# A change to a kernel

A Trainium2 kernel in raw Bass. Each change is traced through the code before it is run; then its result is given, and at the end why.

## The inputs

From the reference program:

~~~python
D_MODEL = 1024
BATCH = 1
SEQ = 512
DEPTH = 1
DEC_BATCH = 1
DEC_SEQ = 512
PAST_LEN = 128
HEAD_DIM = 64
MIX_WIDTH = D_MODEL
A_WIDTH = MIX_WIDTH // 2
B_WIDTH = MIX_WIDTH - A_WIDTH
A_HEADS = A_WIDTH // HEAD_DIM
A_KV_HEADS = A_HEADS // 4
A_GROUP = A_HEADS // A_KV_HEADS
B_HEADS = B_WIDTH // HEAD_DIM
Q_BLOCK = 128
GRID_W = 64
WIN_ROWS = 8
WIN_COLS = 16
ROPE_THETA = 10000.0
ROPE_AXIS_DIM = HEAD_DIM // 2
D_FF = 4 * D_MODEL
EPS = 1e-6
IN_COLS = A_WIDTH + 2 * A_KV_HEADS * HEAD_DIM + 3 * B_WIDTH
kernel_name = "hybrid_gqa_axialrope_natten_encoder"
_drawn_inputs = setup_inputs
def setup_inputs(seed: int = 0) -> dict:
    key = jax.random.key(seed)
    ks = jax.random.split(key, 16)
    f32 = jnp.float32
    def gain(k, shape):
        return (1.0 + 0.02 * jax.random.normal(k, shape)).astype(f32)
    def weight(k, shape, fan_in):
        return (jax.random.normal(k, shape) * fan_in ** -0.5).astype(f32)
    return {
        "x_prompt": jax.random.normal(ks[0], (BATCH, SEQ, D_MODEL), f32),
        "x_sample": jax.random.normal(ks[1], (DEC_BATCH, DEC_SEQ, D_MODEL), f32),
        "norm_attn_g": gain(ks[2], (DEPTH, D_MODEL)),
        "w_in": weight(ks[3], (DEPTH, D_MODEL, IN_COLS), D_MODEL),
        "q_norm_g": gain(ks[4], (DEPTH, HEAD_DIM)),
        "k_norm_g": gain(ks[5], (DEPTH, HEAD_DIM)),
        "nat_rel_bias": (0.1 * jax.random.normal(ks[6], (DEPTH, B_HEADS, 2 * WIN_ROWS - 1, 2 * WIN_COLS - 1))).astype(f32),
        "out_norm_a_g": gain(ks[7], (DEPTH, A_WIDTH)),
        "out_norm_b_g": gain(ks[8], (DEPTH, B_WIDTH)),
        "w_out": weight(ks[9], (DEPTH, MIX_WIDTH, D_MODEL), MIX_WIDTH),
        "norm_mlp_g": gain(ks[10], (DEPTH, D_MODEL)),
        "w_up": weight(ks[11], (DEPTH, D_MODEL, D_FF), D_MODEL),
        "w_down": weight(ks[12], (DEPTH, D_FF, D_MODEL), D_FF),
        "final_norm_g": gain(ks[13], (D_MODEL,)),
    }
def setup_inputs(seed=0):
    import zlib
    import numpy as np
    out = dict(_drawn_inputs(seed))
    spreads = {}
    factors = {'q_norm_g': 5.538,
     'k_norm_g': 4.674,
     'out_norm_a_g': 5.317,
     'out_norm_b_g': 5.513,
     'norm_mlp_g': 3.856,
     'final_norm_g': 2.729}
    for name, (base, spread) in spreads.items():
        noise = np.random.default_rng([zlib.crc32(name.encode()), seed]).standard_normal(out[name].shape)
        drawn = base * np.exp(spread * noise) if base else spread * noise
        out[name] = __import__('jax').numpy.asarray(drawn.astype(out[name].dtype))
    for name, factor in factors.items():
        out[name] = (out[name] * factor).astype(out[name].dtype)
    return out
~~~

## The kernel

This version passes the check below. Parts that the changes do not touch are left out, as marked.

~~~python
from contextlib import ExitStack
import numpy as np
import concourse.bass as bass
from concourse import mybir
F32 = mybir.dt.float32
F32R = mybir.dt.float32r
ALU = mybir.AluOpType
ACT = mybir.ActivationFunctionType
AX_X = mybir.AxisListType.X
P = 128
D = 1024
SEQ = 512
NB = 2
TOK = NB * SEQ
NT = TOK // P
TPB = NT // NB
DT = D // P
HD = 64
AH, KVH, BH = 8, 2, 8
# ... lines 20 to 28 left out
KB0, VB0 = QB0 + BH * HD, QB0 + 2 * BH * HD
# ... lines 30 to 32 left out
TMW = TVB + BH // 2 * A_VW
# ... lines 34 to 47 left out
NA, NBS = NB * AH * TPB, NB * BH * TPB
A_ORDER = [0, 4, 1, 5, 2, 6, 3, 7]
A_HEADS = [(b, h) for b in range(NB) for h in A_ORDER]
B_HEADS = [(b, h) for b in range(NB) for h in range(BH)]
PAIRS = NB * AH // 2
PAIR_SLOTS = 3
HD_SLOTS = 3
STK_SLOTS = 3
# ... lines 56 to 74 left out
def a_out_bank(head):
    return OB_BANK if head == NB * AH - 1 else OA_BANK
# ... lines 77 to 86 left out
def b_at(s, lag=0):
    return s - lag if 0 <= s - lag < NBS else None
# ... lines 89 to 100 left out
FM_BANKS = [4 * b + j for j in range(4) for b in range(NB)]
# ... lines 102 to 110 left out
] + [
    Block("out", "w_out", half * PC, PC, (b,), [(4 * (2 * b + half) + j) % OUT_BANKS for j in range(4)],
          {(0, 0): (1, 1), (1, 0): (2, 0)}.get((b, half)), 3 if b == 0 else 1)
    for b in range(NB) for half in range(2)
# ... lines 115 to 121 left out
PIECE_DOWN = PIECE_UP + NB * DT
# ... lines 123 to 149 left out
UP_BANK = {0: 4, 1: 6, 3: 0, 2: 4, 4: 4, 5: 0, 6: 4}
UP_FRESH = (0, 1, 3)
ROLES = {0: "11", 1: "21", 2: "11", 3: "sum", 4: "12", 5: "22", 6: "21"}
SUMS = {3: 0, 4: 2, 2: 4, 6: 6}
def down_base(c):
    return PIECE_DOWN + 2 * PER_DOWN * c
def up_base(c):
    return down_base(c) - PER_DOWN
def down_piece(c, v, kt):
    return down_base(c) + 2 * place(c, v) + kt
def seven_piece(c, v, kt):
    return up_base(c) + 2 * UP_AT[v] + kt
def seven_done(c, v, j):
    return 2 * VERS * (c - SEVEN) + 2 * UP_AT[v] + j + 1
def copy_no(c, v, j):
    return 6 * (c - SEVEN) + 2 * {0: 0, 3: 1, 2: 2}[v] + j
def phase_of(c, up):
    return 2 * c - 1 if up else 2 * c
def piece_of(c, up, v, kt):
    return seven_piece(c, v, kt) if up else down_piece(c, v, kt)
def sum_no(ph, v, kt):
    return 6 * ph + 2 * (ph // 2) + SUMS[v] + kt
def add_no(c, v, t):
    if c == NCHUNK - 1 and v in (4, 6):
        return TPB * (VERS * c + 5) + LAST_TAIL.index((v, t))
    return TPB * (VERS * c + place(c, v)) + t
def sum_added(c, v, t):
    return TPB * (VERS * c + 5) + t if c == NCHUNK - 1 and v == 4 else add_no(c, v, t)
def bank_added(c, bank):
    return add_no(c, 6 if bank < 4 else 5, bank % 4) + 1
def full_down(c, v, t):
    return add_no(c, v, t) + 1
FULL_BEFORE = [sum(len(x.banks) - 1 for x in BLOCKS[:i]) for i in range(len(BLOCKS) + 1)]
FULL_DOWN = FULL_BEFORE[-1]
NORM_BANKS = {(1, 0): [0, 1, 2, 3], (1, 1): [6, 7],
              (2, 0): [6, 7], (2, 1): [4, 5, 6, 7]}
HSUM_AT = 3 * DT + 4 + 1
def shape_constants():
    t = np.arange(SEQ)
    col, row = t // GH, t % GH
    half = HD // 4
    freqs = (10000.0 ** (-np.arange(half, dtype=np.float32) / np.float32(half))).astype(np.float32)
    cos = np.zeros((SEQ, 2, 2, half), np.float32)
    sin = np.zeros((SEQ, 2, 2, half), np.float32)
    for axis, pos in enumerate((row, col)):
        ang = (pos.astype(np.float32)[:, None] * freqs[None, :]).astype(np.float32)
        cos[:, axis, 0] = cos[:, axis, 1] = np.cos(ang.astype(np.float64))
        sin[:, axis, 0] = -np.sin(ang.astype(np.float64))
        sin[:, axis, 1] = np.sin(ang.astype(np.float64))
    rope = np.stack([cos.reshape(TPB, P, HD), sin.reshape(TPB, P, HD)], 0)
    rope = np.ascontiguousarray(rope.transpose(2, 0, 1, 3)).reshape(P, 2 * TPB * HD)
    mask = np.full((P, 3, NZ, GH), MASKED, np.float32)
    b = np.arange(P) // GH
    for v, tile in enumerate((0, 1, TPB - 1)):
        qc = tile * COLS_PER_TILE + b
        cs = np.clip(qc - WC // 2, 0, GW - WC)
        for z in range(NZ):
            kc = tile * COLS_PER_TILE - WC // 2 + z
            mask[(kc >= cs) & (kc < cs + WC), v, z, :] = 0.0
    return rope, mask.reshape(P, 3 * NZ * GH), np.eye(P, dtype=np.float32)
def encoder_program(nc, xs_in, xTs_in, w_in, bias_tab, w_gains, norm_mlp_gain, final_gain, qk_gains, w_out, w_up, w_down,
                    rope_c, mask_c, ident_c, ys_out, rstd_line):
    with ExitStack() as ctx:
        def sb(name, shape, dt=F32, where=ctx):
            return where.enter_context(nc.sbuf_tensor(name, shape, dt))
        def sem(name):
            return ctx.enter_context(nc.semaphore(name))
        ident = sb("ident", [P, P])
        space = ExitStack()
        turn1_0 = sb("turn1_0", [P, PC], F32, space)
        space.close()
        turnB = sb("turnB", [P, PTB_SLOTS, KW])
        space = ExitStack()
        turn0 = sb("turn0", [P, 2, PC], F32, space)
        space.close()
        k_lo1_1 = sb("k_lo1_1", [P, KVH, SEQ], F32R)
        w_gain = sb("w_gain", [P, 2, DT])
        stat = sb("stat", [P, 4, NT, 2])
        half_ms = sb("half_ms", [P, NT])
        rms = sb("rms", [P, 4, NT, 2])
# ... lines 230 to 236 stand in the diff
        space.close()
        space = ExitStack()
        s4_hi = sb("s4_hi", [P, 4, SEQ], F32R, space)
        space.close()
        w_raw = sb("w_raw", [P, RAW_SLOTS, PC])
        w_hi = sb("w_hi", [P, W_SLOTS, PC], F32R)
        w_lo = sb("w_lo", [P, W_SLOTS, PC], F32R)
        w_pad = sb("w_pad", [P, 32])
        space = ExitStack()
        sqf = sb("sqf", [P, 4, 2, SEQ], F32, space)
        raw11 = sb("raw11", [P, 2, PC], F32, space)
        raw22 = sb("raw22", [P, 2, PC], F32, space)
        space.close()
        biasm = sb("biasm", [P, 3, BH, KW])
        space = ExitStack()
        turn1_1 = sb("turn1_1", [P, PC], F32, space)
        turn2 = sb("turn2", [P, 2, PC], F32, space)
        s2_hi = sb("s2_hi", [P, 4, SEQ], F32R, space)
        s2_lo = sb("s2_lo", [P, 4, SEQ], F32R, space)
        uv_hi = sb("uv_hi", [P, UV_SLOTS, 2, SEQ], F32R, space)
        uv_lo = sb("uv_lo", [P, UV_SLOTS, 2, SEQ], F32R, space)
        s3_hi = sb("s3_hi", [P, 4, SEQ], F32R, space)
        s3_lo = sb("s3_lo", [P, 4, SEQ], F32R, space)
        s4_lo = sb("s4_lo", [P, 4, SEQ], F32R, space)
        space.close()
        space = ExitStack()
        below_sums = sb("below_sums", [P, 3 * PC + 4 * SEQ], F32, space)
        s2_sum = sb("s2_sum", [P, 4, SEQ], F32, space)
        above_s2 = sb("above_s2", [P, 4 * SEQ], F32, space)
        h12 = sb("h12", [P, 4, SEQ], F32, space)
        above_h12 = sb("above_h12", [P, 4 * SEQ], F32, space)
        s1_sum = sb("s1_sum", [P, 4, SEQ], F32, space)
        s3_sum = sb("s3_sum", [P, 4, SEQ], F32, space)
        s4_sum = sb("s4_sum", [P, 4, SEQ], F32, space)
        space.close()
        space = ExitStack()
        below_gain = sb("below_gain", [P, 3 * PC], F32, space)
        out_gain = sb("out_gain", [P, D], F32, space)
        space.close()
        space = ExitStack()
        sB = sb("sB", [P, SB_SLOTS, KW], F32, space)
        probB = sb("probB", [P, PROB_SLOTS, KW], F32, space)
        space.close()
        rope = sb("rope", [P, 2, TPB, HD])
        tab = sb("tab", [P, 4, TPB, HD])
        space = ExitStack()
        rt = sb("rt", [P, 3, QKW], F32, space)
        space.close()
        space = ExitStack()
        stg = sb("stg", [P, 4, SEQ], F32R, space)
        space.close()
        xn = sb("xn", [P, 2, D])
        pj = sb("pj", [P, NT, TMW])
        qkg = sb("qkg", [P, 4, HD])
        hss = sb("hss", [P, NT, AH + KVH])
        negmax = sb("negmax", [P, 2, NA])
        pinv = sb("pinv", [P, NB * (AH + BH), TPB])
# ... lines 294 to 299 stand in the diff
        mask = sb("mask", [P, 3, NZ * GH], F32, space)
        bias_raw = sb("bias_raw", [P, BH, GH * NZ], F32, space)
        space.close()
        space = ExitStack()
        qkb_1 = sb("qkb_1", [P, 2 * BH * HD // P, SEQ], F32, space)
        qkb_0 = sb("qkb_0", [P, 2 * BH * HD // P, SEQ], F32, space)
        space.close()
        space = ExitStack()
        xr_low = sb("xr_low", [P, TPB, D], F32, space)
        turnA_1 = sb("turnA_1", [P, PTA_SLOTS, SEQ], F32, space)
        space.close()
        xr = sb("xr", [P, NT, D])
        space = ExitStack()
        turnA_0 = sb("turnA_0", [P, PTA_SLOTS, SEQ], F32, space)
        vsh_0 = sb("vsh_0", [P, 3, BH // 2 * A_VW], F32, space)
        sqj = sb("sqj", [P, TPB, PC], F32, space)
        sqj_pad = sb("sqj_pad", [P, 2 * DT * SEQ - PTA_SLOTS * SEQ - 3 * (BH // 2) * A_VW - TPB * PC], F32, space)
        k_hh_0 = sb("k_hh_0", [P, KVH, SEQ], F32R, space)
        k_lo1_0 = sb("k_lo1_0", [P, KVH, SEQ], F32R, space)
        q_hl = sb("q_hl", [P, PAIR_SLOTS, 2, SEQ], F32R, space)
        q_hd = sb("q_hd", [P, HD_SLOTS, SEQ], F32R, space)
        stk0 = sb("stk0", [P, 3, SEQ], F32R, space)
        space.close()
        space = ExitStack()
        yo = sb("yo", [P, NT, D], F32, space)
        junk = sb("junk", [P, NT, 2, PC], F32, space)
        space.close()
        hT = [sb(f"hT_{b}", [P, 2, DT, SEQ], F32R) for b in range(NB)]
        turnA, vsh, qkb = (turnA_0, turnA_1), (vsh_0, vsh_1), (qkb_0, qkb_1)
        k_hh, k_lo1 = (k_hh_0, k_hh_1), (k_lo1_0, k_lo1_1)
        ps = [ctx.enter_context(nc.psum_tensor(f"ps{i}", [P, PC], F32)) for i in range(8)]
        xg_ready = sem("xg_ready")
        half_ready = sem("half_ready")
        prep_turned = sem("prep_turned")
        prep_hi = sem("prep_hi")
        prep_lo = sem("prep_lo")
        k_landed = [sem(f"k_landed{b}") for b in range(NB)]
        hd_landed = [sem(f"hd_landed{n}") for n in range(HD_SLOTS)]
        ones_ready = sem("ones_ready")
        line_landed = sem("line_landed")
        row_landed = sem("row_landed")
        stg_ready = sem("stg_ready")
        stk_landed = [sem(f"stk_landed{n}") for n in range(STK_SLOTS)]
        x_left = [sem(f"x_left{t}") for t in range(NT)]
        x_right = [sem(f"x_right{t}") for t in range(NT)]
        w_landed = [sem(f"w_landed{s}") for s in range(RAW_SLOTS)]
        const_landed = sem("const_landed")
        all_ones = sem("all_ones")
        xT_landed = [sem(f"xT_landed{k}") for k in range(DT)]
        pool_landed = sem("pool_landed")
        gain_landed = sem("gain_landed")
        mlp_gain_landed = sem("mlp_gain_landed")
        h_copied = sem("h_copied")
        h_summed = sem("h_summed")
        hs_hi = sem("hs_hi")
        hs_lo = sem("hs_lo")
        seven_full = sem("seven_full")
        blocks_made = sem("blocks_made")
        banks_copied = sem("banks_copied")
        t4_done = sem("t4_done")
        vsh_rest = sem("vsh_rest")
        vsh_landed = [sem(f"vsh_landed{b}") for b in range(NB)]
        xr_landed = [sem(f"xr_landed{b}") for b in range(NB)]
        y_stored = sem("y_stored")
        yrms_ready = sem("yrms_ready")
        yrstd_ready = sem("yrstd_ready")
        y_scaled = sem("y_scaled")
        hi_split = sem("hi_split")
        lo_split = sem("lo_split")
        w_used = sem("w_used")
        bank_full = sem("bank_full")
        act_evac = sem("act_evac")
        dve_evac = sem("dve_evac")
        sumsq = sem("sumsq")
        rms_ready = sem("rms_ready")
        rstd_ready = sem("rstd_ready")
        eps_ready = sem("eps_ready")
        hrms_ready = sem("hrms_ready")
        xn_ready = sem("xn_ready")
        xT_ready = sem("xT_ready")
# ... lines 380 to 392 left out
        sB_done = sem("sB_done")
# ... lines 394 to 410 left out
        uv_hi_ready = sem("uv_hi_ready")
        uv_lo_ready = sem("uv_lo_ready")
        c_added = sem("c_added")
        u_hi_ready = sem("u_hi_ready")
        u_lo_ready = sem("u_lo_ready")
        early_out = [sem(f"early_out{b}") for b in range(NB)]
        late_out = sem("late_out")
        block = ctx.enter_context(nc.Block())
        def over(ap, axis, n):
            shape = list(ap.shape)
            return ap.unsqueeze(axis).to_broadcast(shape[:axis] + [n] + shape[axis:])
        def tok_rows(dram, t):
            rows = dram.rearrange("(r c) d -> c r d", r=GH)
            c0 = (t % TPB) * COLS_PER_TILE
            return rows[c0:c0 + COLS_PER_TILE, :, :]
        def w_piece(n):
            blk, d = BLOCKS[n // DT], n % DT
            dram = {"w_in": w_in, "w_out": w_out, "w_up": w_up}[blk.weight]
            return dram[d * P:(d + 1) * P, blk.col0:blk.col0 + blk.width], blk.width
        def free_slot(eng, n):
            m = n - W_SLOTS
            if m < 0:
                return
            if m < PIECE_DOWN:
                eng.wait_ge(w_used, m + 1)
                return
            c = (m - PIECE_DOWN + PER_DOWN) // (2 * PER_DOWN)
            k = m - up_base(c)
            if m >= down_base(c):
                eng.wait_ge(down_full, 4 * (VERS * c + (m - down_base(c)) // 2 + 1))
            else:
                eng.wait_ge(seven_full, 2 * VERS * (c - SEVEN) + 2 * (k // 2 + 1))
        def up_part(w, slot, kt):
            return w[:, slot, kt * UC:(kt + 1) * UC]
        def raw_block(role, ph, kt):
            if role in ("11", "22"):
                return (raw11 if role == "11" else raw22)[:, kt, :]
            n = ({"12": 0, "21": 1, "sum": 2}[role] - ph) % 3
            return (turn1_0, turn1_1)[kt][:, :] if n == 1 else (turn0 if n == 0 else turn2)[:, kt, :]
        def weight(c, up, v, kt):
            return raw_block(ROLES[v], phase_of(c, up), kt)
        def wait_weight(eng, c, up, v, kt):
            ph = phase_of(c, up)
            if v in (0, 1, 5):
                eng.wait_ge(b_landed[{0: 0, 1: 2, 5: 3}[v]], 32 * (ph + 1))
            elif v == 6 and not up:
                eng.wait_ge(t4_done, 2 * c + kt + 1)
            else:
                eng.wait_ge(t_done, sum_no(ph, v, kt) + 1)
        def operand(name):
            return {"A11": (hT[0][:, 0, 0:4], hT[0][:, 1, 0:4]), "A12": (hT[0][:, 0, 4:8], hT[0][:, 1, 4:8]),
                    "S1": (hT[1][:, 0, 0:4], hT[1][:, 1, 0:4]), "A21": (hT[1][:, 0, 0:4], hT[1][:, 1, 0:4]),
                    "A22": (hT[1][:, 0, 4:8], hT[1][:, 1, 4:8]), "S2": (s2_hi, s2_lo), "S3": (s3_hi, s3_lo),
                    "S4": (s4_hi, s4_lo)}[name]
        def h_part(name, part, kt):
            return operand(name)[part][:, kt, :]
        def h_f32(name, part, kt):
            return operand(name)[part][:, kt, :].bitcast(F32)
        def u_source(name, kt):
            return sqf[:, {"A11": 0, "S2": 0, "A12": 1, "S4": 1, "S1": 2, "S3": 2, "A22": 3}[name], kt, :]
        def split_waits_raw(eng, n):
            eng.wait_ge(w_landed[n % RAW_SLOTS], (n // RAW_SLOTS + 1) * 16)
        def wait_bank(eng, full_before, pos, nbanks, last_piece):
            if pos < nbanks - 1:
                eng.wait_ge(bank_full, full_before + (pos + 1))
            else:
                eng.wait_ge(w_used, last_piece + 1)
        ACT0, DVE0 = 12, 28
        DVE1 = DVE0 + 2 * NT
        def half_of(t, late):
            return slice(PC, D) if late == (t < TPB) else slice(0, PC)
        LAST_SQUARES = [(t, late) for late in (False, True) for t in range(TPB)] + [
            (4, False), (5, False), (4, True), (6, False), (7, False), (5, True), (6, True), (7, True)]
        STORE_ORDER = [(0, True), (1, True), (0, False), (1, False), (2, True), (3, True), (2, False), (4, True),
                       (4, False), (3, False), (5, True), (5, False), (6, True), (6, False), (7, True), (7, False)]
        def late_square_no(t):
            return SQ0[3] + LAST_SQUARES.index((t, True))
        def early_square_no(t):
            return SQ0[3] + LAST_SQUARES.index((t, False))
        def added_of(t, late):
# ... lines 491 to 497 stand in the diff
        def _(sp):
            def load_x(t, dst, landed):
                sp.dma_start(dst, tok_rows(xs_in[t // TPB], t)).then_inc(landed, 16)
            def load_x_half(t, h):
                cols = slice(h * PC, (h + 1) * PC)
                sp.dma_start(pj[:, t, cols], tok_rows(xs_in[t // TPB], t)[:, :, cols]).then_inc((x_left, x_right)[h][t], 16)
            def load_piece(n, src, width):
                if n >= RAW_SLOTS:
                    sp.wait_ge(lo_split, n - RAW_SLOTS + 1)
                sp.dma_start(w_raw[:, n % RAW_SLOTS, 0:width], src).then_inc(w_landed[n % RAW_SLOTS], 16)
            def load_pieces(n0, n1):
                for n in range(n0, n1):
                    src, width = w_piece(n)
                    load_piece(n, src, width)
            def load_xT(b, k):
                if b:
                    sp.wait_ge(hT_lo_ready, k + 1)
                sp.dma_start(qkb_0[:, k, :], xTs_in[b][k * P:(k + 1) * P, :]).then_inc(xT_landed[k], 16)
            def load_x_tile(t):
                load_x_half(t, 0)
                load_x_half(t, 1)
            def write_line(t0, t1):
                sp.wait_ge(rstd_ready, t1)
                for t in range(t0, t1):
                    sp.dma_start(rstd_line[0:1, t * P:(t + 1) * P].rearrange("o q -> q o"), rstd[:, 0, t, 0:1]).then_inc(
                        line_landed, 16)
            load_xT(0, 0)
            sp.dma_start(w_gain[:, :, :].rearrange("p m d -> p (m d)"), w_gains).then_inc(gain_landed, 16)
            load_pieces(0, 1)
            for k in range(1, DT):
                load_xT(0, k)
                load_pieces(k, k + 1)
            for t in range(TPB // 2):
                load_x_tile(t)
            for k in range(6):
                load_xT(1, k)
                load_pieces(DT + k, DT + k + 1)
                if k == 0:
                    for t in range(TPB // 2, TPB):
                        load_x_tile(t)
            load_x_tile(4)
            load_xT(1, 6)
            load_pieces(DT + 6, DT + 7)
            load_x_tile(5)
            load_xT(1, 7)
            load_pieces(DT + 7, 2 * DT)
            load_x_tile(6)
            load_x_tile(7)
            load_pieces(2 * DT, 2 * DT + 3)
            sp.dma_start(rope[:, :, :, :].rearrange("p a t d -> p (a t d)"), rope_c).then_inc(pool_landed, 16)
            sp.dma_start(qkg[:, :, :].rearrange("p a d -> p (a d)"),
                         qk_gains[0:1, :].to_broadcast([P, 4 * HD])).then_inc(pool_landed, 16)
            sp.dma_start(mask[:, :, :].rearrange("p v z -> p (v z)"), mask_c).then_inc(pool_landed, 16)
            for h in range(BH):
                src = bass.AP(bias_tab.tensor, h * BLEN, [[1, COLS_PER_TILE], [BROW, GH], [1, GH * NZ]])
                sp.dma_start(bias_raw[:, h, :], src).then_inc(pool_landed, 16)
                if h < DT - 3:
                    load_pieces(2 * DT + 3 + h, 2 * DT + 4 + h)
                if h == 0:
                    write_line(0, TPB)
            sp.dma_start(ident[:, :], ident_c).then_inc(const_landed, 16)
            load_pieces(3 * NT, 3 * NT + 3)
            write_line(TPB, NT)
            load_pieces(3 * NT + 3, 3 * NT + 6)
            sp.wait_ge(line_landed, 16 * NT)
            sp.dma_start(rstd_row[:, :, :].rearrange("p b q -> p (b q)"),
                         rstd_line[0:1, :].to_broadcast([P, TOK])).then_inc(row_landed, 16)
            load_pieces(3 * NT + 6, PIECE_OUT)
            def load_stack(head):
                sp.wait_ge(stg_ready, head // 2 + 1)
                if head >= STK_SLOTS:
                    sp.wait_ge(sB_done, TPB * (head - STK_SLOTS + 1))
                rows = slice(head % 2 * HD, (head % 2 + 1) * HD)
                landed = stk_landed[head % STK_SLOTS]
                for part, dst in enumerate((slice(0, HD), slice(HD, P))):
                    sp.dma_start(stk_at(head)[dst, 0, :].bitcast(F32), stg[rows, part, :].bitcast(F32)).then_inc(landed, 16)
                    sp.dma_start(stk_at(head)[dst, 1:3, :].bitcast(F32), stg[rows, 2:4, :].bitcast(F32)).then_inc(landed, 16)
            top, bottom = slice(0, HD), slice(HD, P)
            def copy_k(b):
                sp.wait_ge(prep_hi, PREP_NO["K", b] + 1)
                k = k_hh[b]
                sp.dma_start(k[bottom, 0, :].bitcast(F32), k[top, 0, :].bitcast(F32)).then_inc(k_landed[b], 16)
                sp.dma_start(k[top, 1, :].bitcast(F32), k[bottom, 1, :].bitcast(F32)).then_inc(k_landed[b], 16)
            def copy_q(head):
                sp.wait_ge(prep_hi, PREP_NO["Q", head // 2] + 1)
                if head >= HD_SLOTS:
                    sp.wait_ge(st_done, TPB * (head - HD_SLOTS + 1))
                rows = (top, bottom)[head % 2]
                sp.dma_start(q_hd[rows, head % HD_SLOTS, :].bitcast(F32),
                             q_hl[rows, (head // 2) % PAIR_SLOTS, head % 2, :].bitcast(F32)).then_inc(
                                 hd_landed[head % HD_SLOTS], 16)
            def load_vsh(b, c0, c1, landed):
                t0 = b * TPB
                sp.dma_start(vsh[b][0:64, :, c0:c1], pj[64:P, t0:t0 + 3, TVB + c0:TVB + c1]).then_inc(landed, 16)
# ... lines 592 to 602 stand in the diff
            sp.wait_ge(rope_done, NT)
# ... lines 604 to 610 stand in the diff
                        copy_q(head)
                if s == PREPS[PREP_NO["K", 1]][0] + 3:
                    copy_k(1)
                if s == 6:
                    load_vsh(1, 0, TMW - TVB, vsh_landed[1])
# ... lines 616 to 623 stand in the diff
            for t in range(TPB, NT):
                load_pieces(PIECE_OUT + 2 * t - TPB, PIECE_OUT + 2 * t - TPB + 2)
                load_x(t, xr[:, t, :], xr_landed[1])
            load_pieces(PIECE_OUT + 2 * NT - TPB, PIECE_UP)
            def load_down(c, n):
                r0, c0 = c * FC + (n // 2) * UC, (n % 2) * PC
                for kt in range(2):
                    sp.dma_start(raw_block(("11", "12", "21", "22")[n], phase_of(c, False), kt),
                                 w_down[r0 + kt * P:r0 + (kt + 1) * P, c0:c0 + PC]).then_inc(b_landed[n], 16)
            def load_seven(c, n):
                c0 = c * FC + (n % 2) * UC
                for kt in range(2):
                    r0 = (n // 2) * 4 * P + kt * 2 * P
                    dst = raw_block(("11", "12", "21", "22")[n], phase_of(c, True), kt)
                    sp.dma_start(dst.rearrange("p (k c) -> p k c", k=2), w_up[r0:r0 + 2 * P, c0:c0 + UC].rearrange(
                        "(k p) c -> p k c", p=P)).then_inc(b_landed[n], 16)
            def wait_raw(n, c, up):
                sp.wait_ge(lo_split, piece_of(c, up, {1: 3, 0: 2, 2: 4, 3: 5}[n], 1) + 1)
                if n == 0:
                    if up:
                        sp.wait_ge(t_done, sum_no(phase_of(c, up), 6, 1) + 1)
                    else:
                        sp.wait_ge(t4_done, 2 * (c + 1))
            sp.wait_ge(yA_written, NB * AH)
            sp.wait_ge(yB_written, NB * BH)
            for n in (0, 1, 3, 2):
                load_down(0, n)
            load_pieces(PIECE_UP, PIECE_DOWN)
            for c in range(SEVEN, S_CH):
                for n in (1, 0, 2, 3):
                    wait_raw(n, c - 1, False)
                    load_seven(c, n)
                for n in (1, 0, 2, 3):
                    wait_raw(n, c, True)
                    load_down(c, n)
            sp.wait_ge(seven_full, 2 * VERS * (S_CH - SEVEN))
            sp.dma_start(out_gain[:, :], final_gain.to_broadcast([P, D])).then_inc(gain_landed, 16)
            for t, late in STORE_ORDER:
                if late:
                    sp.wait_ge(late_out, t + 1)
                else:
                    sp.wait_ge(early_out[t // TPB], t % TPB + 1)
                cols = half_of(t, late)
                sp.dma_start(tok_rows(ys_out[t // TPB], t)[:, :, cols], yo[:, t, cols]).then_inc(y_stored, 16)
            sp.wait_ge(y_stored, 16 * len(STORE_ORDER))
        def norm_no(m, t):
            return m * NT + t - (TPB if m else 0)
        def y_part(t, j):
            if j == 0:
                return pj[:, t, 0:D // 2].rearrange("p (g c) -> p g c", c=2 * HD)
            return pj[:, t, TVB:TMW].rearrange("p (g c) -> p g c", c=A_VW)[:, :, 1:1 + 2 * HD]
        def norm_src(m, t):
            if m == 0:
                return [(pj[:, t, 0:D], 0, D)]
            if m == 1:
                return [(pj[:, t, 0:D // 2].rearrange("p (g c) -> p g c", c=2 * HD), 0, D // 2),
                        (pj[:, t, TVB:TMW].rearrange("p (g c) -> p g c", c=A_VW)[:, :, 1:1 + 2 * HD], D // 2, D)]
            return [(xr[:, t, :], 0, D)]
        def norm_dst(m, t, c0, c1):
            dst = xn[:, t % 2, c0:c1]
            return dst.rearrange("p (g c) -> p g c", c=2 * HD) if m == 1 else dst
        SQ0 = [0, NT, 3 * NT, 4 * NT]
        def norm_src_wait(eng, m, t):
            if m == 0:
                eng.wait_ge(x_left[t], 16)
                eng.wait_ge(x_right[t], 16)
            elif m == 1:
                eng.wait_ge(yA_written, AH * (t // TPB + 1))
                eng.wait_ge(yB_written, BH * (t // TPB + 1))
            else:
                eng.wait_ge(dve_evac, DVE0 + NT * (t // TPB) + TPB + t % TPB + 1)
        def act_square(act, m, t):
            norm_src_wait(act, m, t)
            if m * NT + t >= 2:
                act.wait_ge(xT_ready, 2 * ((m - 1) * NT + t - 1))
            parts = norm_src(m, t)
            for g, (src, c0, c1) in enumerate(parts):
                nc.scalar.activation(norm_dst(m, t, c0, c1), src, ACT.Square,
                                     accum_out=stat[:, m, t, g:g + 1]).then_inc(sumsq, 1)
            n = len(parts)
# ... lines 704 to 842 left out
        def _(pe):
# ... lines 844 to 889 left out
            def run_block(i, bank_wait, also=None):
# ... lines 891 to 893 left out
                for k in range(DT - 2 if paired else DT):
# ... lines 895 to 898 left out
                    if i < NB:
# ... lines 900 to 941 left out
            def turn_prep(n):
                what, m = PREPS[n][1]
                b = m if what == "K" else m // (PAIRS // NB)
                c0 = TKA if what == "K" else (m % (PAIRS // NB)) * P
# ... lines 946 to 986 left out
            def score_b(n):
                q = n % TPB
                head = n // TPB
                if q == 0:
                    pe.wait_ge(stk_landed[head % STK_SLOTS], 64 * (head // STK_SLOTS + 1))
# ... lines 992 to 997 left out
                mm.then_inc(sB_done, 1)
# ... lines 999 to 1009 left out
            def values_a(u):
# ... lines 1011 to 1013 left out
                if u == NA - TPB:
                    pe.wait_ge(yB_written, NB * BH)
# ... lines 1016 to 1070 left out
            def out_wait(i):
                def wait(pos, bank):
                    if i in (0, 2):
                        wait_turned(1, (i // 2) * TPB + pos)
                    if i == 0 and BLOCKS[N_PJ].banks[pos] == OB_BANK:
                        pe.wait_ge(yA_written, NB * AH)
# ... lines 1077 to 1163 left out
        def _(act):
# ... lines 1165 to 1330 left out
            def run_blocks(i0, i1, at_end):
                for i in range(i0, i1):
                    for k in range(DT):
# ... lines 1334 to 1337 left out
                        if i < NB:
# ... lines 1339 to 1375 left out
            def exp_a(u):
# ... lines 1377 to 1381 left out
                if u == TPB * AH:
                    act.wait_ge(stg_ready, PAIRS // NB)
# ... lines 1384 to 1395 left out
            def y_square(i):
                t, j = i // 2, i % 2
                if i == 0:
                    act.wait_ge(yA_written, AH)
                    act.wait_ge(yB_written, BH)
# ... lines 1401 to 1465 left out
        def _(dve):
# ... lines 1467 to 1727 left out
            def bias_max(n):
                (b, h), q = B_HEADS[n // TPB], n % TPB
                dve.wait_ge(sB_done, n + 1)
# ... lines 1731 to 1738 left out
            def run_blocks(i0, i1, at_end):
                for i in range(i0, i1):
                    for k in range(DT):
# ... lines 1742 to 1750 left out
                        if i < NB:
# ... lines 1752 to 1873 left out
        def _(pool):
# ... lines 1875 to 1886 left out
            pool.wait_ge(pool_landed, 16 * (3 + BH))
            for v, (w0, z0, n) in enumerate(B_VALID):
                for h in range(BH):
# ... lines 1890 to 1927 left out
            def stage(pair):
                b, j = pair // (PAIRS // NB), pair % (PAIRS // NB)
# ... lines 1930 to 1932 left out
                else:
                    for head in (2 * pair - 2, 2 * pair - 1):
                        pool.wait_ge(stk_landed[head % STK_SLOTS], 64 * (head // STK_SLOTS + 1))
                q, k = qkb[b][:, j, :], qkb[b][:, BH * HD // P + j, :]
# ... lines 1937 to 2009 left out
def kernel(**inputs):
# ... lines 2011 to 2021 left out
    bias = np.asarray(inputs["nat_rel_bias"])[0, :, ::-1, ::-1].reshape(BH, -1)
# ... lines 2023 to 2043 left out
~~~

## The check

Each version is built for the chip and then run in the instruction-level simulator with its race detector on. The run must end, and the outputs must be finite and agree with the reference within bounds. A version can fail by a data race, a semaphore race, a deadlock, NaN or inf, wrong values, a read of memory that it has not written, or a refusal by the build. The simulator fills memory that was never written with NaN and refuses most reads of bytes that still belong to an earlier tile.

## Change 1, to the kernel above

~~~diff
--- before.py
+++ after.py
@@ -230,7 +230,8 @@
         rstd = sb("rstd", [P, 4, NT, 2])
         eps = sb("eps", [P, 1])
         space = ExitStack()
-        stk12 = sb("stk12", [P, STK_SLOTS - 1, 3, SEQ], F32R, space)
+        stk2 = sb("stk2", [P, 3, SEQ], F32R, space)
+        below_k = sb("below_k", [P, 3 * SEQ], F32, space)
         k_hh_1 = sb("k_hh_1", [P, KVH, SEQ], F32R, space)
         gap = sb("gap", [P, PC], F32, space)
         vsh_1 = sb("vsh_1", [P, 3, BH // 2 * A_VW], F32, space)
@@ -294,6 +295,9 @@
         rstd_row = sb("rstd_row", [P, NB, SEQ])
         ones = sb("ones", [P, P])
         row_pad = sb("row_pad", [P, 864 - SEQ - P])
+        space = ExitStack()
+        stk1 = sb("stk1", [P, 3, SEQ], F32R, space)
+        space.close()
         mlp_gain = sb("mlp_gain", [P, D])
         gain_pad = sb("gain_pad", [P, 1024])
         space = ExitStack()
@@ -491,7 +495,7 @@
             v = (5 if t < TPB else 6) if late else (1 if t < TPB else 4)
             return sum_added(NCHUNK - 1, v, t % TPB) + 1
         def stk_at(head):
-            return stk0 if head % STK_SLOTS == 0 else stk12[:, head % STK_SLOTS - 1, :, :]
+            return (stk0, stk1, stk2)[head % STK_SLOTS]
         def copy_slot(head):
             return max(PREPS[PREP_NO["Q", head // 2]][0] + 3, TPB * (head - HD_SLOTS) + A0 + LAG_S + TPB + 1)
         @block.sync
@@ -592,11 +596,12 @@
                 sp.dma_start(vsh[b][64:P, :, c0:c1], pj[0:64, t0 + 1:t0 + 4, TVB + c0:TVB + c1]).then_inc(landed, 16)
             sp.wait_ge(w_used, PIECE_OUT - DT)
             load_stack(0)
+            load_stack(1)
             copy_k(0)
             copy_q(0)
             copy_q(1)
             sp.wait_ge(lo_split, PIECE_OUT)
-            load_stack(1)
+            load_stack(2)
             sp.wait_ge(w_used, PIECE_OUT)
             sp.wait_ge(act_evac, ACT0)
             sp.wait_ge(dve_evac, DVE0)
@@ -604,7 +609,7 @@
             load_vsh(0, 0, A_VW, vsh_landed[0])
             load_vsh(0, A_VW, TMW - TVB, vsh_rest)
             for s in range(NBS):
-                if s % TPB == 0 and s // TPB + 2 < NB * BH:
+                if s and s % TPB == 0 and s // TPB + 2 < NB * BH:
                     load_stack(s // TPB + 2)
                 for head in range(2, NB * AH):
                     if s == copy_slot(head):
@@ -616,8 +621,8 @@
             sp.wait_ge(stg_ready, PAIRS)
             for t in range(TPB):
                 load_x(t, xr[:, t, :], xr_landed[0])
+            sp.wait_ge(sB_done, NBS)
             sp.dma_start(mlp_gain[:, :], norm_mlp_gain.to_broadcast([P, D])).then_inc(mlp_gain_landed, 16)
-            sp.wait_ge(sB_done, NBS)
             load_pieces(PIECE_OUT, PIECE_OUT + RAW_SLOTS)
             sp.wait_ge(vA_done, NA)
             sp.wait_ge(st_done, NA)
~~~

### Trace

1. Hunks in order.
- Hunk 1: `stk12` becomes `stk2` plus `below_k`, at the head of the space that holds `k_hh_1`, `gap`, `vsh_1`.
- Hunk 2: a new space holds `stk1`, over the start of `mlp_gain`.
- Hunk 3: `stk_at` picks from `(stk0, stk1, stk2)`.
- Hunk 4: `load_stack(1)` moves up beside `load_stack(0)`; `load_stack(2)` takes its former place.
- Hunk 5: the loop skips its load at s = 0.
- Hunk 6: `sB_done` is waited for before the `mlp_gain` DMA instead of after it.

2. Layout of hunk 1. `stk12` was 2·3·512·4 = 12288 bytes per partition. `stk2` is 6144 and `below_k` 3·512·4 = 6144, so `k_hh_1` stays at offset 12288. `stk2` has the bytes of the former `stk12[:, 0]`. No printed line uses `below_k`. Shape `[P, 3, SEQ]` suits `stk_at(head)[dst, 0, :]` and `[dst, 1:3, :]`.

3. Does `stk1` fit, and who else uses its bytes? It needs 6144; `mlp_gain` is 4096 and `gain_pad` 4096, 8192 together, so it ends before `mask`, `bias_raw`, `qkb_1` and `xr`. The spaces that begin after `biasm` and may reach this far hold MLP sums and operands. Their work on these bytes follows the out block, whose weights are loaded only after `sp.wait_ge(sB_done, NBS)`. `rt` is 3·640·4 = 7680 bytes if QKW is the 640 query and key columns; `stg` is 8192 and so is `xn`, so neither passes `xn`. No printed early writer touches these bytes.

4. Is all of `stk1` written before its read? `load_stack(1)` issues four DMAs, on partitions 0:64 and 64:128, row 0 and rows 1:3 each. That raises `stk_landed[1]` by 64, and `score_b` waits `64 * (head // STK_SLOTS + 1)` = 64 for head 1. The Trainium skill's DMA page says the full increment means all data has landed; this is a full count over all four.

5. Can `load_stack(1)` run early? It waits `stg_ready` 1, as head 0 does, and reads the other 64 rows of the same staged pair. Its target no longer overlays weight buffers, so the `lo_split` wait is not needed for it. Stage 1 waits for heads 0 and 1 on `stk_landed`, so `stg` is not overwritten before both copies land.

6. Is the new target of `load_stack(2)` free? Before, head 1 wrote exactly these bytes after `sp.wait_ge(lo_split, PIECE_OUT)`. Head 2 now follows that same wait, so the last raw weight reads those bytes could meet are ordered in the same way. The later `load_pieces(PIECE_OUT, ...)` still follows `sB_done >= NBS`.

7. Does head 2 block the queue? It waits `stg_ready` 2, so stage 1 must finish. Stage 1 waits for heads 0 and 1, both issued earlier; `copy_k(0)`, `copy_q(0)` and `copy_q(1)` also precede it. What now comes later is `load_vsh(0, ...)`. A deadlock would follow if stage 1 sat behind Pool work that depends on `vsh_landed`. The Pool order and lines 1930 to 1932 are left out, so this cannot be closed outright; no printed line makes staging depend on `vsh`.

8. Can stage 1 now start too early and overwrite `rt` or `xn` through `stg`? Stage 0 already writes all of `stg`, so those users must be done, or ordered, by then. No printed line shows a user returning between the stages, though the hidden lines hold that order.

9. Loop trips. s = 0 skips; s = 4 loads head 3 into `stk0` after `sB_done` 4; s = 8 loads head 4 into `stk1` after `sB_done` 8, when heads 0 and 1 are scored; s = 52 loads head 15 after `sB_done` 52. Heads 0 to 15 each load once. Head 3 waits `stg_ready` 2, so Pool has passed its wait for head 0 before the next increments; head 4 waits `stg_ready` 3, after stage 1 consumed head 1. Head 5 also waits `stg_ready` 3, after stage 2 waited for head 2. The semaphore phases stay separate.

10. Hunk 6. The `mlp_gain` DMA overwrites `stk1` bytes. `sB_done >= 64` means that every score matmul, head 13 (the last in slot 1) included, has completed, so the write is ordered. The out pieces already waited on the same value, so a consumer after the out block cannot deadlock. The printed part shows no earlier consumer.

11. Forecast: a pass. The riskiest new access is the `mlp_gain` write over `stk1`, closed by the moved `sp.wait_ge(sB_done, NBS)`. The residual doubt is a hang at `load_stack(2)` if the unseen Pool order puts stage 1 behind work needing `vsh`; a hidden user of the `gain_pad` bytes ranks below that.

Verdict before the run: it passes the check (chance of passing: 77 in 100).

### Result

The version passed the check.

## Why change 1 passed

A near version failed with a data race:

~~~text
RaceCondition: I-235: this dma_start's destination overlaps its source; nothing orders one packet's write against another packet's read of the same bytes (measured torn on trn2 when they ride different engines)
~~~

From that version to this one:

~~~diff
--- before.py
+++ after.py
@@ -287,7 +287,4 @@
         stg = sb("stg", [P, 4, SEQ], F32R, space)
         space.close()
-        space = ExitStack()
-        stk1 = sb("stk1", [P, 3, SEQ], F32R, space)
-        space.close()
         xn = sb("xn", [P, 2, D])
         pj = sb("pj", [P, NT, TMW])
@@ -299,4 +296,7 @@
         ones = sb("ones", [P, P])
         row_pad = sb("row_pad", [P, 864 - SEQ - P])
+        space = ExitStack()
+        stk1 = sb("stk1", [P, 3, SEQ], F32R, space)
+        space.close()
         mlp_gain = sb("mlp_gain", [P, D])
         gain_pad = sb("gain_pad", [P, 1024])
@@ -622,6 +622,6 @@
             for t in range(TPB):
                 load_x(t, xr[:, t, :], xr_landed[0])
+            sp.wait_ge(sB_done, NBS)
             sp.dma_start(mlp_gain[:, :], norm_mlp_gain.to_broadcast([P, D])).then_inc(mlp_gain_landed, 16)
-            sp.wait_ge(sB_done, NBS)
             load_pieces(PIECE_OUT, PIECE_OUT + RAW_SLOTS)
             sp.wait_ge(vA_done, NA)
~~~

The risky choice is where `stk1` lives. `load_stack` copies `stg` into `stk_at(head)`, so the slot must not share bytes with `stg`. In this version `stk1` opens after `row_pad`, at `mlp_gain`. `stg` is 8192 bytes and opens where `xn` (8192) does, so it ends where `pj` begins, below `stk1`.

The near version opened `stk1` straight after the `stg` space closed, hence at the same base by the code's allocation. The copy `stk_at(head)[dst, 1:3, :]` from `stg[rows, 2:4, :]` then writes bytes 2048 to 6144 and reads 4096 to 8192. Where `dst` equals `rows`, bytes 4096 to 6144 of each partition are in both. As the message puts it, this `dma_start`'s destination overlaps its source, and nothing orders one packet's write against another packet's read of the same bytes. I-235 is likely this copy in `load_stack(1)`, with `dst` 64:128. The DMA page likewise states no order across the 16 engines.

The new place has one cost: the `mlp_gain` load writes over `stk1`. The moved `sp.wait_ge(sB_done, NBS)`, 64 score groups, holds that load until the last slot-1 head, 13, is scored. No run is shown of this placement without that move.

On a chip. No chip run of this version is shown, and a pass in the simulator leaves that open.

The trace in hindsight. Step 3 decided the address and step 10 the `mlp_gain` order. Step 3 does not name the space of `sB` and `probB`, which begins after `biasm` too and whose names point to attention scores, live with `stk1`. `SB_SLOTS`, `PROB_SLOTS` and `KW` are not printed, but to reach `stk1` that space would have to cover all of `pj`, which `load_vsh` still reads inside the loop over `s`, so step 3 is not shown false. The clean run reports no conflict there in the simulator.

No step asked whether a stack copy overlaps its own source; step 3 answers it only through the sizes. Steps 7 and 8 rested on left-out Pool lines and `stg` users. The pass settles step 7's hang and reports no race for step 8 or `gain_pad` in the simulator.

To carry over. When a DMA's destination buffer is moved into a reused region, compare its byte and partition range with that same DMA's source, then check that the next writer of the region waits for the buffer's last reader.
